# A change to a kernel

A Trainium2 kernel in Tile for eight cores. Each change is traced through the code before it is run; then its result is given, and at the end why.

## The reference

~~~python
import jax, jax.numpy as jnp
from jax import lax
import numpy as np
D_MODEL = 1024
BATCH = 1
SEQ = 1024
DEPTH = 1
CHUNK = 64
D_MIX = D_MODEL
D_HGRN = D_MIX // 2
D_CONV = D_MIX - D_HGRN
HGRN_HEAD_DIM = 128
HGRN_HEADS = D_HGRN // HGRN_HEAD_DIM
CONV_WIDTH = 3
CONV_GROUPS = 8
EPS = 1e-6
IN_COLS = 4 * D_HGRN + 4 * D_CONV
kernel_name = "hgrn2_shortconv_parallel_hybrid"
def rmsnorm(x, g):
    xf = x.astype(jnp.float32)
    y = xf * lax.rsqrt(jnp.mean(xf * xf, axis=-1, keepdims=True) + EPS)
    return (y * g.astype(jnp.float32)).astype(x.dtype)
def grouped_rmsnorm(x, g, n_groups):
    bsz, s, w = x.shape
    xf = x.astype(jnp.float32).reshape(bsz, s, n_groups, w // n_groups)
    y = xf * lax.rsqrt(jnp.mean(xf * xf, axis=-1, keepdims=True) + EPS)
    return (y.reshape(bsz, s, w) * g.astype(jnp.float32)).astype(x.dtype)
def hgrn2_chunkwise(q, log_f, k, v):
    bsz, s, h, dk = q.shape
    dv = v.shape[-1]
    nc = s // CHUNK
    def split(t):
        return t.reshape(bsz, nc, CHUNK, h, t.shape[-1]).transpose(0, 3, 1, 2, 4)
    q, log_f, k, v = (split(t).astype(jnp.float32) for t in (q, log_f, k, v))
    b = jnp.cumsum(log_f, axis=3)
    g = b[..., -1:, :]
    q_dec = q * jnp.exp(b)
    k_inv = k * jnp.exp(-b)
    k_end = k * jnp.exp(g - b)
    causal = jnp.tril(jnp.ones((CHUNK, CHUNK), dtype=bool))
    scores = jnp.einsum('bhnck,bhnsk->bhncs', q_dec, k_inv)
    scores = jnp.where(causal, scores, 0.0)
    o_intra = jnp.einsum('bhncs,bhnsv->bhncv', scores, v)
    chunk_update = jnp.einsum('bhnsk,bhnsv->bhnkv', k_end, v)
    chunk_decay = jnp.exp(g[..., 0, :])
    def step(state, inp):
        dec, upd = inp
        return dec[..., None] * state + upd, state
    s0 = jnp.zeros((bsz, h, dk, dv), jnp.float32)
    _, s_before = lax.scan(step, s0, (jnp.moveaxis(chunk_decay, 2, 0),
                                      jnp.moveaxis(chunk_update, 2, 0)))
    s_before = jnp.moveaxis(s_before, 0, 2)
    o_inter = jnp.einsum('bhnck,bhnkv->bhncv', q_dec, s_before)
    o = o_intra + o_inter
    return o.transpose(0, 2, 3, 1, 4).reshape(bsz, s, h, dv)
def causal_depthwise_conv(u, w):
    c = u.shape[-1]
    return lax.conv_general_dilated(
        u, w.astype(u.dtype)[:, None, :], window_strides=(1,),
        padding=[(CONV_WIDTH - 1, 0)],
        dimension_numbers=('NWC', 'WIO', 'NWC'), feature_group_count=c)
def setup_float32(seed: int = 0) -> dict:
    key = jax.random.key(0)
    ks = jax.random.split(key, 9)
    f32 = jnp.float32
    x = jax.random.normal(ks[0], (BATCH, SEQ, D_MODEL), f32)
    norm_gain = 1.0 + 0.02 * jax.random.normal(ks[1], (DEPTH, D_MODEL), f32)
    w_in = jax.random.normal(ks[2], (DEPTH, D_MODEL, IN_COLS), f32) * D_MODEL ** -0.5
    lb_logits = 1.0 + 0.1 * jax.random.normal(ks[3], (DEPTH + 1, D_HGRN), f32)
    conv_w = jax.random.normal(ks[4], (DEPTH, CONV_WIDTH, D_CONV), f32) * CONV_WIDTH ** -0.5
    hgrn_norm_gain = 1.0 + 0.02 * jax.random.normal(ks[5], (DEPTH, D_HGRN), f32)
    conv_norm_gain = 1.0 + 0.02 * jax.random.normal(ks[6], (DEPTH, D_CONV), f32)
    w_out = jax.random.normal(ks[7], (DEPTH, D_MIX, D_MODEL), f32) * D_MIX ** -0.5
    final_norm_gain = 1.0 + 0.02 * jax.random.normal(ks[8], (D_MODEL,), f32)
    return {"x": x, "norm_gain": norm_gain, "w_in": w_in, "lb_logits": lb_logits,
            "conv_w": conv_w, "hgrn_norm_gain": hgrn_norm_gain,
            "conv_norm_gain": conv_norm_gain, "w_out": w_out,
            "final_norm_gain": final_norm_gain}
def reference_float32(x, norm_gain, w_in, lb_logits, conv_w, hgrn_norm_gain,
              conv_norm_gain, w_out, final_norm_gain):
    bsz, s, _ = x.shape
    lower_bounds = jnp.cumsum(jax.nn.softmax(lb_logits.astype(jnp.float32), axis=0), axis=0)
    splits = [D_HGRN, 2 * D_HGRN, 3 * D_HGRN, 4 * D_HGRN,
              4 * D_HGRN + D_CONV, 4 * D_HGRN + 2 * D_CONV, 4 * D_HGRN + 3 * D_CONV]
    for l in range(DEPTH):
        h = rmsnorm(x, norm_gain[l])
        proj = jnp.einsum('bsd,dc->bsc', h, w_in[l])
        q, f_logit, i_in, z_a, u, gate_b, gate_c, z_b = jnp.split(proj, splits, axis=-1)
        lb = lower_bounds[l]
        f = lb + (1.0 - lb) * jax.nn.sigmoid(f_logit.astype(jnp.float32))
        log_f = jnp.log(f)
        k = 1.0 - f
        hs = (bsz, s, HGRN_HEADS, HGRN_HEAD_DIM)
        o_a = hgrn2_chunkwise(q.reshape(hs), log_f.reshape(hs), k.reshape(hs), i_in.reshape(hs))
        o_a = grouped_rmsnorm(o_a.reshape(bsz, s, D_HGRN).astype(x.dtype),
                              hgrn_norm_gain[l], HGRN_HEADS)
        o_a = o_a * jax.nn.silu(z_a)
        y_b = gate_b * causal_depthwise_conv(gate_c * u, conv_w[l])
        o_b = grouped_rmsnorm(y_b, conv_norm_gain[l], CONV_GROUPS) * jax.nn.silu(z_b)
        mixed = jnp.concatenate([o_a, o_b], axis=-1)
        x = x + jnp.einsum('bsc,cd->bsd', mixed, w_out[l])
    return rmsnorm(x, final_norm_gain)
_drawn_inputs = setup_float32
def setup_float32(seed=0):
    import zlib
    import numpy as np
    out = dict(_drawn_inputs(seed))
    spreads = {}
    factors = {}
    for name, (base, spread) in spreads.items():
        noise = np.random.default_rng([zlib.crc32(name.encode()), seed]).standard_normal(out[name].shape)
        drawn = base * np.exp(spread * noise) if base else spread * noise
        out[name] = __import__('jax').numpy.asarray(drawn.astype(out[name].dtype))
    for name, factor in factors.items():
        out[name] = (out[name] * factor).astype(out[name].dtype)
    return out
def setup_inputs():
    return {k: jnp.asarray(v).astype(jnp.bfloat16) for k, v in setup_float32(0).items()}
def reference(**inputs):
    out = reference_float32(**{k: v.astype(jnp.float32) for k, v in inputs.items()})
    return jax.tree.map(lambda v: v.astype(jnp.bfloat16), out)
~~~

## The kernel

This version passes the check below.

~~~python
import ml_dtypes
import numpy as np
import concourse.bass as bass
import concourse.tile as tile
from concourse import mybir
from concourse.kernels.custom_comms.operand import DstId, remote_transfer
from concourse.libnrt import (
    TRN2_NUM_CORES_PER_NODE,
    PhysicalAddress,
    get_dma_mask_from_physical,
    logical_to_physical_core_id,
)
NODE = TRN2_NUM_CORES_PER_NODE
FP = mybir.dt.float32
BF = mybir.dt.bfloat16
ACT = mybir.ActivationFunctionType
ALU = mybir.AluOpType
P = 128
T = 512
EPS = 1e-6
def input_shard_spec():
    heads = ("core_b", "hbm")
    return {
        "x": (None, "core_a", None),
        "lb_logits": (None, heads),
        "conv_w": (None, None, heads),
        "hgrn_norm_gain": (None, heads),
        "conv_norm_gain": (None, heads),
    }
def _peer(node, lg, rank):
    src = logical_to_physical_core_id(lg, node, trn_type="TRN2")
    dst = logical_to_physical_core_id(lg - lg % 8 + rank, node, trn_type="TRN2")
    pa = PhysicalAddress.from_phys(dst)
    return DstId(rid=pa.rid, pnc=pa.pnc), get_dma_mask_from_physical(src, dst)
def _pick(mask, taken, n):
    free = [e for e in range(16) if (mask & ~taken) >> e & 1][:n]
    assert len(free) == n
    return sum(1 << e for e in free)
def kernel(tc: tile.TileContext, ins: dict, outs: list) -> None:
    nc = tc.nc
    x = ins["x"][0]
    w_in = ins["w_in"][0]
    w_out = ins["w_out"][0]
    out = outs[0][0]
    eye = np.eye(P, dtype=np.float32)
    s = np.arange(P)
    tri = (s[:, None] % 64 <= s[None, :64]).astype(np.float32)
    blk = (s[:, None] // 64 == s[None, :] // 64).astype(np.float32) / 64.0
    ctab = nc.inline_tensor(np.concatenate([eye, tri, blk], axis=1).astype(ml_dtypes.bfloat16), name="ctab")
    with (
        tc.sbuf_pool(name="sb", bufs=1) as sb,
        tc.psum_pool(name="ps", bufs=8) as ps,
    ):
        def bank(shape, dt=FP, name="bank"):
            return ps.tile(shape, dt, name=name, tag="bank")
        E = mybir.EngineType
        ms = tc.manual_schedule(engines={E.Activation, E.PE, E.DVE, E.Pool})
        ms.__enter__()
        nc.scalar.preload_act_table_set("silu_and_others")
        xt = []
        h_t = nc.tensor.partition_id() % 4
        for m in range(4):
            xm = sb.tile([P, 1024], BF, name=f"x{m}")
            nc.sync.dma_start(out=xm[:], in_=x[m * P : (m + 1) * P, :])
            xt.append(xm)
        rows = sb.tile([16, P], BF, name="rows")
        cst = sb.tile([P, 320], BF, name="cst")
        warm = sb.tile([P, T], BF, name="warm")
        nc.vector.memset(rows[:], 0.0)
        nc.vector.memset(warm[:], 0.0)
        nc.scalar.dma_start(out=cst[:], in_=ctab[:, :])
        nc.scalar.dma_start(out=rows[0:8, :], in_=ins["norm_gain"][0].rearrange("(r c) -> r c", c=P))
        nc.scalar.dma_start(out=rows[10:12, :], in_=ins["lb_logits"][:, :])
        nc.gpsimd.dma_start(out=rows[8:9, :], in_=ins["hgrn_norm_gain"][:, :])
        nc.gpsimd.dma_start(out=rows[9:10, :], in_=ins["conv_norm_gain"][:, :])
        nc.gpsimd.dma_start(out=rows[12:15, :], in_=ins["conv_w"][0])
        ident = cst[:, 0:128]
        tri2 = cst[:, 128:192]
        blkones = cst[:, 192:320]
        pid = nc.sync.partition_id()
        h_s = pid % 4
        col = dict(q=0, f=1, i=2, za=3, u=4, b=5, c=6, zb=7)
        w_v = w_in.rearrange("(k p) c -> p k c", p=P)
        W = {g: sb.tile([P, 8, P], BF, name=f"w_{g}") for g in col}
        def load_w(g):
            nc.sync.dma_start(out=W[g][:], in_=w_v[:, :, bass.ds(h_s * P + col[g] * 512, P)])
        for g in ("f", "i", "q", "u", "c"):
            load_w(g)
        wo = sb.tile([P, 8, 1024], BF, name="wo")
        def load_wo(which):
            for n in which:
                row = ((h_g + n % 4) % 4) * P + n // 4 * 512
                nc.gpsimd.dma_start(out=wo[:, n, :], in_=w_out[bass.ds(row, P), :])
        hh = sb.tile([P, 8, 2], BF, name="hh")
        s_in = sb.tile([P, P], BF, name="s_in")
        mix_in = [sb.tile([P, 3, P], BF, name=f"mix_in{i}") for i in range(2)]
        rb = sb.tile([P, 8, 1024], BF, name="rb")
        coll = tc.collective(
            replica_groups=[list(range(8))],
            shared_outs=[hh[:], s_in[:], mix_in[0][:], mix_in[1][:], rb[:]],
            sems=14,
        )
        cc = coll.__enter__()
        sem_x, sem_s = cc.sems[:2]
        sem_m = cc.sems[2:4]
        sem_o = [None] + list(cc.sems[4:11])
        sem_h = [None] + list(cc.sems[11:14])
        def arms():
            for arm in tc.SwitchCoreId([mybir.EngineType.Pool], n=4 * NODE):
                yield arm.node_id_4 & 1, arm.logical, arm.logical % 8
        zero = sb.tile([P, P], BF, name="zero")
        nc.gpsimd.memset(zero[:], 0.0)
        ones = sb.tile([P, P], BF, name="ones")
        nc.vector.memset(ones[:], 1.0 / P)
        unit = sb.tile([P, P], BF, name="unit")
        nc.vector.memset(unit[:], 1.0)
        nhalf = sb.tile([P, 1], FP, name="nhalf")
        nc.gpsimd.memset(nhalf[:], -0.5)
        epst = sb.tile([P, 1], FP, name="epst")
        nc.vector.memset(epst[:], EPS)
        reset = sb.tile([P, 2, P], BF, name="reset")
        nc.vector.memset(reset[:], 1.0)
        nc.vector.memset(reset[:, :, 0:1], 0.0)
        sc = sb.tile([P, 4, P], BF, name="sc")
        nc.vector.memset(sc[:], 0.0)
        par = sb.tile([P, 16], FP, name="par")
        lbd = sb.tile([P, 4], FP, name="lbd")
        nfb = sb.tile([P, 1], FP, name="nfb")
        gain_a, gain_b = par[:, 8:9], par[:, 9:10]
        fa, fb = lbd[:, 2:3], lbd[:, 3:4]
        cw = par[:, 12:15]
        hT = sb.tile([P, 8, T], BF, name="hT")
        ss = sb.tile([P, 8], FP, name="ss")
        rs = sb.tile([P, 4], FP, name="rs")
        diag = [sb.tile([P, P], BF, name=f"diag{m}") for m in range(4)]
        junk = [sb.tile([P, 1024], BF, name=f"junk{m}") for m in range(4)]
        hx = sb.tile([P, 8, 2], BF, name="hx")
        wb = bank([P, T])
        def spin(n):
            for _ in range(n):
                nc.tensor.matmul(wb[:], warm[:, 0:P], warm[:], start=True, stop=True)
        spin(3)
        CUT = 640
        def stat_act(m):
            nc.scalar.activation(junk[m][:, 0:CUT], xt[m][:, 0:CUT], ACT.Square, scale=1.0 / 32, accum_out=ss[:, m : m + 1])
        def stat_dve(m):
            nc.vector.scalar_tensor_tensor(
                junk[m][:, CUT:], xt[m][:, CUT:], 1.0 / 1024, xt[m][:, CUT:], ALU.mult, ALU.mult, accum_out=ss[:, m + 4 : m + 5])
        def stat_end(m):
            c = ss[:, m : m + 1]
            nc.vector.tensor_scalar(c, c, ss[:, m + 4 : m + 5], EPS, ALU.add, ALU.add)
            nc.gpsimd.tensor_tensor(rs[:, m : m + 1], c, nhalf[:], ALU.pow)
        def mkdiag(m):
            nc.vector.tensor_scalar(diag[m][:], ident, rs[:, m : m + 1], None, ALU.mult)
        pp = bank([P, 16], BF)
        def trans(tp, m):
            for k in range(8):
                nc.tensor.matmul(
                    tp[k // 2][:, k % 2, (m % 2) * P : (m % 2 + 1) * P], xt[m][:, k * P : (k + 1) * P], ident, start=True, stop=True)
        def evac_dve(pair, tp, j):
            sl = slice(pair * 256, (pair + 1) * 256)
            nc.vector.tensor_tensor(
                hT[:, 2 * j : 2 * j + 2, sl], tp[j][:], par[:, 2 * j : 2 * j + 2].unsqueeze(2).to_broadcast([P, 2, 256]), ALU.mult)
        def evac_act(pair, tp, j):
            sl = slice(pair * 256, (pair + 1) * 256)
            for i in range(2):
                k = 2 * j + i
                nc.scalar.activation(hT[:, k, sl], tp[j][:, i, :], ACT.Copy, scale=par[:, k : k + 1])
        th = sb.tile([P, T], FP, name="th")
        lf = sb.tile([P, T], FP, name="lf")
        kk = sb.tile([P, T], FP, name="kk")
        b = sb.tile([P, 4, P], FP, name="b")
        be = sb.tile([P, 4, P], FP, name="be")
        enb = sb.tile([P, T], FP, name="enb")
        eb = sb.tile([P, 4, P], FP, name="eb")
        kinv = sb.tile([P, T], BF, name="kinv")
        flat = lambda ap: ap.rearrange("p a c -> p (a c)")
        rsb = sb.tile([P, T], BF, name="rsb")
        tp0 = [bank([P, 2, 256]) for _ in range(4)]
        tp1 = [bank([P, 2, 256]) for _ in range(4)]
        for m in range(2):
            stat_act(m)
            stat_dve(m)
            stat_end(m)
            trans(tp0, m)
        nc.tensor.transpose(pp[:], rows[:], cst[0:16, 0:16])
        stat_act(2)
        stat_dve(2)
        nc.vector.tensor_copy(par[:], pp[:])
        evac_dve(0, tp0, 0)
        evac_act(0, tp0, 2)
        stat_end(2)
        mkdiag(0)
        evac_dve(0, tp0, 1)
        evac_act(0, tp0, 3)
        nc.vector.tensor_sub(lbd[:, 0:1], par[:, 10:11], par[:, 11:12])
        trans(tp1, 2)
        trans(tp1, 3)
        stat_dve(3)
        stat_act(3)
        nc.scalar.activation(lbd[:, 1:2], lbd[:, 0:1], ACT.Tanh, scale=0.5)
        mkdiag(1)
        evac_dve(1, tp1, 0)
        stat_end(3)
        h_g = nc.gpsimd.partition_id() % 4
        evac_act(1, tp1, 2)
        evac_dve(1, tp1, 1)
        evac_act(1, tp1, 3)
        mkdiag(2)
        mkdiag(3)
        nc.vector.tensor_scalar(lbd[:, 2:3], lbd[:, 1:2], 0.25, 0.75, ALU.mult, ALU.add)
        nc.vector.tensor_scalar(lbd[:, 3:4], lbd[:, 1:2], -0.25, 0.25, ALU.mult, ALU.add)
        nc.vector.tensor_scalar(nfb[:], fb, -1.0, None, ALU.mult)
        rs_ps = [bank([P, 256]) for _ in range(2)]
        f_ps = [bank([P, 256]) for _ in range(2)]
        korder = [0, 1, 4, 5, 2, 3, 6, 7]
        def proj_f(hf):
            for k in korder:
                nc.tensor.matmul(f_ps[hf][:], W["f"][:, k, :], hT[:, k, hf * 256 : (hf + 1) * 256], start=(k == 0), stop=(k == 7))
        def rs_rows(hf):
            for m in (2 * hf, 2 * hf + 1):
                nc.tensor.matmul(rs_ps[hf][:, (m % 2) * P : (m % 2 + 1) * P], unit[:], diag[m][:], start=True, stop=True)
        def tanh_f(hf):
            sl = slice(hf * 256, (hf + 1) * 256)
            nc.vector.tensor_tensor(th[:, sl], f_ps[hf][:], rsb[:, sl], ALU.mult)
            nc.scalar.activation(th[:, sl], th[:, sl], ACT.Tanh, scale=0.5)
        def save_rs(hf):
            nc.scalar.copy(rsb[:, hf * 256 : (hf + 1) * 256], rs_ps[hf][:])
        v_ps = bank([P, 4, P])
        def proj_v(ms_):
            for m in ms_:
                for k in range(8):
                    nc.tensor.matmul(v_ps[:, m, :], hT[:, k, m * P : (m + 1) * P], W["i"][:, k, :], start=(k == 0), stop=(k == 7))
        proj_f(0)
        rs_rows(0)
        save_rs(0)
        for k in korder:
            nc.tensor.matmul(f_ps[1][:], W["f"][:, k, :], hT[:, k, 256:], start=(k == 0), stop=(k == 7))
            if k == 3:
                rs_rows(1)
        save_rs(1)
        tanh_f(0)
        proj_v(range(4))
        tanh_f(1)
        nc.vector.tensor_tensor(hx[:], hT[:, :, 510:512], rsb[:, 510:512].unsqueeze(1).to_broadcast([P, 8, 2]), ALU.mult)
        for node, lg, r in arms():
            dst, mask = _peer(node, lg, r ^ 4)
            cc.remote_dma_fused([remote_transfer(
                dst_ids=[dst], dma_engine_mask=_pick(mask, 0, 4), remote_sem=sem_x.sem,
                src=flat(hx[:]) if r < 4 else zero[:, 0:16], dst=flat(hh[:]))])
        nc.vector.memset(W["b"][:, 0, 0:1], 0.0)
        for g in ("b", "za", "zb"):
            load_w(g)
        xr = sb.tile([P, 1024], BF, name="xr")
        nc.sync.dma_start(out=xr[:], in_=x[bass.ds(h_s * P, P), :])
        fg = sb.tile([P, 1024], BF, name="fg")
        nc.sync.dma_start(out=fg[:], in_=ins["final_norm_gain"][None, :].to_broadcast([P, 1024]))
        hn = sb.tile([P, 8, T], BF, name="hn")
        for k in range(4):
            nc.gpsimd.tensor_tensor(hn[:, k, :], hT[:, k, :], rsb[:], ALU.mult)
        cc.wait_inc(sem_x, 4, acquire=[hh[:]])
        load_wo([0, 4])
        def proj_k(acc, g, ks, rhs):
            for k in ks:
                nc.tensor.matmul(acc, W[g][:, k, :], rhs(k), start=(k == 0), stop=(k == 7))
        def raw(k):
            return hT[:, k, :]
        def full(k):
            return hn[:, k, :]
        nc.scalar.preload_act_table_set("natural_log_exp_and_others")
        halves = [(slice(h * 256, (h + 1) * 256), slice(2 * h, 2 * h + 2)) for h in range(2)]
        for sl, s2 in halves:
            nc.scalar.activation(lf[:, sl], th[:, sl], ACT.Ln, bias=fa, scale=fb)
            nc.vector.tensor_scalar(kk[:, sl], th[:, sl], nfb[:], fb, ALU.mult, ALU.add)
        for k in range(4, 8):
            nc.vector.tensor_tensor(hn[:, k, :], hT[:, k, :], rsb[:], ALU.mult)
        v = sb.tile([P, 4, P], BF, name="v")
        for m in range(4):
            nc.scalar.activation(v[:, m, :], v_ps[:, m, :], ACT.Copy, scale=rs[:, m : m + 1])
        q_ps = bank([P, T])
        proj_k(q_ps[:], "q", range(8), raw)
        for sl, s2 in halves:
            nc.vector.tensor_tensor_scan(flat(b[:, s2, :]), flat(reset[:]), lf[:, sl], 0.0, ALU.mult, ALU.add)
            nc.vector.tensor_tensor(be[:, s2, :], b[:, s2, :], b[:, s2, 63:64].to_broadcast([P, 2, P]), ALU.subtract)
        for sl, s2 in halves:
            nc.scalar.activation(enb[:, sl], flat(be[:, s2, :]), ACT.Exp, scale=-1.0)
            nc.vector.tensor_mul(kinv[:, sl], kk[:, sl], enb[:, sl])
        nc.scalar.activation(flat(eb[:]), flat(be[:]), ACT.Exp)
        e63 = sb.tile([P, 4], FP, name="e63")
        nc.scalar.activation(e63[:], b[:, :, 63], ACT.Exp)
        u_p = bank([P, T])
        proj_k(u_p[:], "u", range(8), raw)
        kT_ps = bank([P, 4, P], BF)
        for m in range(4):
            nc.tensor.transpose(kT_ps[:, m, :], kinv[:, m * P : (m + 1) * P], ident)
        c_p = bank([P, T])
        def proj_c(ks):
            for k in ks:
                nc.tensor.matmul(c_p[:], W["c"][:, k, :], hn[:, k, :], start=(k == 4), stop=(k == 3))
        proj_c([4, 5, 6])
        kT = sb.tile([P, 4, P], BF, name="kT")
        nc.scalar.copy(kT[:], kT_ps[:])
        us = sb.tile([P, T], BF, name="us")
        ur = sb.tile([P, T], FP, name="ur")
        nc.scalar.copy(ur[:], u_p[:])
        nc.gpsimd.tensor_tensor(us[:], ur[:], rsb[:], ALU.mult)
        ebr = sb.tile([P, T], FP, name="ebr")
        nc.vector.tensor_mul(ebr[:], flat(eb[:]), rsb[:])
        qd = sb.tile([P, 4, P], BF, name="qd")
        nc.vector.tensor_mul(flat(qd[:]), q_ps[:], ebr[:])
        G = sb.tile([P, 4], FP, name="G")
        nc.vector.tensor_mul(G[:, 0:3], eb[:, 0:3, 127], e63[:, 1:4])
        up = bank([P, 4, P])
        for m in range(4):
            nc.tensor.matmul(up[:, m, :], kT[:, m, :], v[:, m, :], start=True, stop=True)
        proj_c([7, 0, 1, 2, 3])
        X = [None]
        t0 = sb.tile([P, P], FP, name="t0")
        nc.vector.tensor_copy(t0[:], up[:, 0, :])
        tcur = t0[:]
        pf = sb.tile([P, 4], FP, name="pf")
        nc.gpsimd.tensor_copy(pf[:, 0:1], e63[:, 0:1])
        for m in range(3):
            xm = sb.tile([P, P], BF, name=f"X{m + 1}")
            tn = sb.tile([P, P], FP, name=f"t{m + 1}")
            nc.vector.scalar_tensor_tensor(tn[:], tcur, G[:, m : m + 1], up[:, m + 1, :], ALU.mult, ALU.add)
            nc.scalar.activation(xm[:], tcur, ACT.Copy, scale=G[:, m : m + 1])
            X.append(xm)
            tcur = tn[:]
            nc.gpsimd.tensor_tensor(pf[:, m + 1 : m + 2], pf[:, m : m + 1], G[:, m : m + 1], ALU.mult)
        s_end = sb.tile([P, P], BF, name="s_end")
        nc.vector.tensor_scalar(s_end[:], tcur, eb[:, 3, 127:128], None, ALU.mult)
        for node, lg, r in arms():
            dst, mask = _peer(node, lg, r ^ 4)
            cc.remote_dma_fused([remote_transfer(
                dst_ids=[dst], dma_engine_mask=_pick(mask, 0, 8), remote_sem=sem_s.sem,
                src=s_end[:] if r < 4 else zero[:], dst=s_in[:])])
        cc.wait_inc(sem_s, 8, acquire=[s_in[:]])
        sd_ps = bank([P, 4, 64])
        sf_ps = bank([64, 4, 64])
        for m in range(4):
            lo, hi = kinv[:, m * P : m * P + 64], kinv[:, m * P + 64 : (m + 1) * P]
            nc.tensor.matmul(sd_ps[0:64, m, :], lo, qd[:, m, 0:64], start=True, stop=True)
            nc.tensor.matmul(sd_ps[64:128, m, :], hi, qd[:, m, 64:], start=True, stop=True)
            nc.tensor.matmul(sf_ps[:, m, :], lo, qd[:, m, 64:], start=True, stop=True)
        nc.scalar.copy(sc[0:64, :, 64:], sf_ps[:])
        hal = bank([P, 2, 2])
        for gi, g in enumerate(("u", "c")):
            for k in range(8):
                nc.tensor.matmul(hal[:, gi, :], W[g][:, k, :], hh[:, k, :], start=(k == 0), stop=(k == 7))
        hs = sb.tile([P, 2, 2], BF, name="hs")
        nc.scalar.copy(hs[:], hal[:])
        cu = sb.tile([P, T + 2], BF, name="cu")
        nc.gpsimd.tensor_tensor(cu[:, 0:2], hs[:, 0, :], hs[:, 1, :], ALU.mult)
        qf = sb.tile([P, 4, P], BF, name="qf")
        nc.gpsimd.tensor_tensor(qf[:], qd[:], pf[:].unsqueeze(2).to_broadcast([P, 4, P]), ALU.mult)
        load_wo([1, 2, 3, 5, 6, 7])
        nc.vector.tensor_mul(cu[:, 2:], c_p[:], us[:])
        y1 = sb.tile([P, T], FP, name="y1")
        nc.scalar.activation(y1[:], cu[:, 0:T], ACT.Copy, scale=cw[:, 0:1])
        for lo in (0, 64):
            part = slice(lo, lo + 64)
            nc.vector.tensor_tensor(
                sc[part, :, part], sd_ps[part], tri2[part].unsqueeze(1).to_broadcast([64, 4, 64]), ALU.mult)
        y2 = sb.tile([P, T], FP, name="y2")
        nc.vector.scalar_tensor_tensor(y2[:], cu[:, 1 : T + 1], cw[:, 1:2], y1[:], ALU.mult, ALU.add)
        y3 = sb.tile([P, T], FP, name="y3")
        nc.vector.scalar_tensor_tensor(y3[:], cu[:, 2 : T + 2], cw[:, 2:3], y2[:], ALU.mult, ALU.add)
        b_p = bank([P, T])
        proj_k(b_p[:], "b", range(5), full)
        o_ps = bank([P, T])
        for m in range(4):
            nc.tensor.matmul(o_ps[:, m * P : (m + 1) * P], v[:, m, :], sc[:, m, :], start=(m == 0), stop=False, skip_group_check=True)
        for m in range(1, 4):
            nc.tensor.matmul(o_ps[:, m * P : (m + 1) * P], X[m][:], qd[:, m, :], start=False, stop=False, skip_group_check=True)
        nc.tensor.matmul(o_ps[:], s_in[:], flat(qf[:]), start=False, stop=True, skip_group_check=True)
        proj_k(b_p[:], "b", range(5, 8), full)
        sq_a = sb.tile([P, T], BF, name="sq_a")
        nc.scalar.activation(sq_a[:], o_ps[:], ACT.Square)
        yb = sb.tile([P, T], BF, name="yb")
        nc.vector.tensor_mul(yb[:], b_p[:], y3[:])
        sq_b = sb.tile([P, T], BF, name="sq_b")
        nc.vector.tensor_mul(sq_b[:], yb[:], yb[:])
        t_p = [bank([P, 4, g]) for g in (1, 2)]
        r_p = [bank([P, 4, P]) for _ in range(2)]
        za_p = bank([P, T])
        zb_p = [bank([P, 256]) for _ in range(2)]
        lt = [sb.tile([P, 4, g], FP, name=f"lt{g}") for g in (1, 2)]
        rt = [sb.tile([P, 4, g], BF, name=f"rt{g}") for g in (1, 2)]
        rw = [sb.tile([P, 4, g, P // g], BF, name=f"rw{g}") for g in (1, 2)]
        og = sb.tile([P, T], FP, name="og")
        nc.scalar.activation(og[:], o_ps[:], ACT.Copy, scale=gain_a)
        def means(ab):
            sq, col_ = ((sq_a, ones[:, 0:1]), (sq_b, blkones[:, 0:P:64]))[ab]
            for m in range(4):
                nc.tensor.matmul(t_p[ab][:, m, :], sq[:, m * P : (m + 1) * P], col_, start=True, stop=True)
            nc.scalar.activation(lt[ab][:], t_p[ab][:], ACT.Ln, bias=epst[:])
            nc.scalar.activation(rt[ab][:], lt[ab][:], ACT.Exp, scale=-0.5)
            g = ab + 1
            nc.vector.tensor_copy(rw[ab][:], rt[ab][:].unsqueeze(3).to_broadcast([P, 4, g, P // g]))
        def spread(ab):
            for m in range(4):
                nc.tensor.matmul(r_p[ab][:, m, :], flat(rw[ab][:, m]), ident, start=True, stop=True)
        def proj_zb(hf, ks):
            for k in ks:
                nc.tensor.matmul(
                    zb_p[hf][:], W["zb"][:, k, :], hn[:, k, hf * 256 : (hf + 1) * 256], start=(k == 0), stop=(k == 7))
        proj_k(za_p[:], "za", range(1), full)
        means(0)
        proj_k(za_p[:], "za", range(1, 5), full)
        means(1)
        spread(0)
        proj_k(za_p[:], "za", range(5, 8), full)
        proj_zb(0, range(4))
        spread(1)
        proj_zb(0, range(4, 8))
        proj_zb(1, range(8))
        on = [sb.tile([P, T], BF, name=f"on{ab}") for ab in range(2)]
        sz_b = sb.tile([P, T], BF, name="sz_b")
        mix = [sb.tile([P, T], BF, name=f"mix{h}") for h in range(2)]
        def send_mix(ab):
            for node, lg, r in arms():
                tr, taken = [], 0
                for slot in range(3):
                    j = (r - slot - 1) % 4
                    dst, mask = _peer(node, lg, (r & 4) + j)
                    m = _pick(mask, taken, 4)
                    taken |= m
                    tr.append(remote_transfer(
                        dst_ids=[dst], dma_engine_mask=m, remote_sem=sem_m[ab].sem,
                        src=mix[ab][:, j * P : (j + 1) * P], dst=mix_in[ab][:, slot, :]))
                cc.remote_dma_fused(tr)
        nc.vector.tensor_mul(on[0][:], og[:], flat(r_p[0][:]))
        nc.vector.scalar_tensor_tensor(on[1][:], yb[:], gain_b, flat(r_p[1][:]), ALU.mult, ALU.mult)
        nc.scalar.preload_act_table_set("silu_and_others")
        sz_a = sb.tile([P, T], BF, name="sz_a")
        for hf in range(2):
            sl = slice(hf * 256, (hf + 1) * 256)
            nc.scalar.activation(sz_a[:, sl], za_p[:, sl], ACT.Silu)
            nc.vector.tensor_mul(mix[0][:, sl], on[0][:, sl], sz_a[:, sl])
        send_mix(0)
        for hf in range(2):
            sl = slice(hf * 256, (hf + 1) * 256)
            nc.scalar.activation(sz_b[:, sl], zb_p[hf][:], ACT.Silu)
            nc.vector.tensor_mul(mix[1][:, sl], on[1][:, sl], sz_b[:, sl])
        send_mix(1)
        nc.scalar.preload_act_table_set("natural_log_exp_and_others")
        pid_a = nc.scalar.partition_id()
        for ab in range(2):
            cc.wait_inc(sem_m[ab], 12, acquire=[mix_in[ab][:]])
        y = sb.tile([P, 1024], BF, name="y")
        yss = sb.tile([P, 9], FP, name="yss")
        yj = sb.tile([P, 1024], BF, name="yj")
        yo = sb.tile([P, 1024], BF, name="yo")
        cols = [slice(n * 256, (n + 1) * 256) for n in range(4)]
        acc = [bank([P, c.stop - c.start]) for c in cols]
        for a, c in zip(acc, cols):
            nc.tensor.matmul(a[:], ident, xr[:, c], start=True, stop=False)
        for ab in range(2):
            for a, c in zip(acc, cols):
                nc.tensor.matmul(a[:], mix[ab][:, bass.ds(h_t * P, P)], wo[:, 4 * ab, c], start=False, stop=False)
        for a, c in zip(acc, cols):
            for h in range(3):
                nc.tensor.matmul(a[:], mix_in[0][:, h, :], wo[:, 1 + h, c], start=False, stop=False)
        for n, (a, c) in enumerate(zip(acc, cols)):
            for h in range(3):
                nc.tensor.matmul(a[:], mix_in[1][:, h, :], wo[:, 5 + h, c], start=False, stop=(h == 2))
            nc.scalar.activation(yj[:, c], a[:], ACT.Square, accum_out=yss[:, n : n + 1])
        def gain(n):
            nc.vector.tensor_tensor(y[:, cols[n]], acc[n][:], fg[:, cols[n]], ALU.mult)
        gain(0)
        nc.vector.tensor_scalar(yss[:, 4:5], yss[:, 0:1], 1.0 / 1024, EPS, ALU.mult, ALU.add)
        gain(1)
        for n in (1, 2):
            nc.vector.scalar_tensor_tensor(yss[:, 4 + n : 5 + n], yss[:, n : n + 1], 1.0 / 1024, yss[:, 3 + n : 4 + n], ALU.mult, ALU.add)
        gain(2)
        gain(3)
        nc.scalar.activation(yss[:, 7:8], yss[:, 3:4], ACT.Ln, scale=1.0 / 1024, bias=yss[:, 6:7])
        nc.scalar.activation(yss[:, 8:9], yss[:, 7:8], ACT.Exp, scale=-0.5)
        lr = [slice(0, 512), slice(512, 1024)]
        for c in lr:
            nc.vector.tensor_scalar(yo[:, c], y[:, c], yss[:, 8:9], None, ALU.mult)
        ms.__exit__(None, None, None)
        via = {6: 3, 7: 5}
        back = {3: 6, 5: 7}
        for node, lg, r in arms():
            if r == 0:
                for k in (1, 2, 3):
                    for c, sem in zip(lr, (sem_h[k], sem_o[k])):
                        cc.wait_inc(sem, 16, acquire=[rb[:, k, c]])
                for k in range(4, 8):
                    cc.wait_inc(sem_o[k], 16 if k == 6 else 8, acquire=[rb[:, k, :]])
            else:
                def send(to, n, src, slot, sem):
                    dst, mask = _peer(node, lg, to)
                    cc.remote_dma_fused([remote_transfer(
                        dst_ids=[dst], dma_engine_mask=_pick(mask, 0, n), remote_sem=sem.sem, src=src, dst=slot)])
                if r < 4:
                    for c, sem in zip(lr, (sem_h[r], sem_o[r])):
                        send(0, 16, yo[:, c], rb[:, r, c], sem)
                else:
                    send(via.get(r, 0), 16 if r == 7 else 8, yo[:], rb[:, r, :], sem_o[r])
                if r in back:
                    k = back[r]
                    cc.wait_inc(sem_o[k], 8 if r == 3 else 16, acquire=[rb[:, k, :]])
                    send(0, 16 if r == 3 else 8, rb[:, k, :], rb[:, k, :], sem_o[k])
        coll.__exit__(None, None, None)
        def store(eng, idx, k, c, src):
            eng.dma_start(out=out[k * P : (k + 1) * P, c], in_=src, cond=(idx == 0))
        full_row = slice(0, 1024)
        sp, act = (nc.sync, pid), (nc.scalar, pid_a)
        store(*sp, 0, lr[0], yo[:, lr[0]])
        store(*act, 0, lr[1], yo[:, lr[1]])
        for q, k, n in ((sp, 1, 0), (act, 1, 1), (sp, 2, 0), (act, 3, 0), (sp, 4, 2), (act, 2, 1), (sp, 3, 1), (act, 5, 2), (sp, 6, 2), (act, 7, 2)):
            c = (lr + [full_row])[n]
            store(*q, k, c, rb[:, k, c])
~~~

## The check

Each version is built for the chip and then run in the instruction-level simulator with its race detector on. The run must end, and the outputs must be finite and agree with the reference within bounds. A version can fail by a data race, a semaphore race, a deadlock, NaN or inf, wrong values, a read of memory that it has not written, or a refusal by the build. The simulator fills memory that was never written with NaN and refuses most reads of bytes that still belong to an earlier tile. Tile gives a tile its slot at its first write; tiles of one tag take their slots in the order in which the code first writes them, while other ready work may be reordered; a deadlock over slots is found when the kernel is built.

## Change 1, to the kernel above

~~~diff
--- before.py
+++ after.py
@@ -91,24 +91,23 @@
             for n in which:
                 row = ((h_g + n % 4) % 4) * P + n // 4 * 512
                 nc.gpsimd.dma_start(out=wo[:, n, :], in_=w_out[bass.ds(row, P), :])
-        hh = sb.tile([P, 8, 2], BF, name="hh")
-        s_in = sb.tile([P, P], BF, name="s_in")
+        s_in = sb.tile([P, P + 2], BF, name="s_in")
         mix_in = [sb.tile([P, 3, P], BF, name=f"mix_in{i}") for i in range(2)]
         rb = sb.tile([P, 8, 1024], BF, name="rb")
         coll = tc.collective(
             replica_groups=[list(range(8))],
-            shared_outs=[hh[:], s_in[:], mix_in[0][:], mix_in[1][:], rb[:]],
-            sems=14,
+            shared_outs=[s_in[:], mix_in[0][:], mix_in[1][:], rb[:]],
+            sems=13,
         )
         cc = coll.__enter__()
-        sem_x, sem_s = cc.sems[:2]
-        sem_m = cc.sems[2:4]
-        sem_o = [None] + list(cc.sems[4:11])
-        sem_h = [None] + list(cc.sems[11:14])
+        sem_s = cc.sems[0]
+        sem_m = cc.sems[1:3]
+        sem_o = [None] + list(cc.sems[3:10])
+        sem_h = [None] + list(cc.sems[10:13])
         def arms():
             for arm in tc.SwitchCoreId([mybir.EngineType.Pool], n=4 * NODE):
                 yield arm.node_id_4 & 1, arm.logical, arm.logical % 8
-        zero = sb.tile([P, P], BF, name="zero")
+        zero = sb.tile([P, P + 2], BF, name="zero")
         nc.gpsimd.memset(zero[:], 0.0)
         ones = sb.tile([P, P], BF, name="ones")
         nc.vector.memset(ones[:], 1.0 / P)
@@ -134,7 +133,6 @@
         rs = sb.tile([P, 4], FP, name="rs")
         diag = [sb.tile([P, P], BF, name=f"diag{m}") for m in range(4)]
         junk = [sb.tile([P, 1024], BF, name=f"junk{m}") for m in range(4)]
-        hx = sb.tile([P, 8, 2], BF, name="hx")
         wb = bank([P, T])
         def spin(n):
             for _ in range(n):
@@ -242,13 +240,6 @@
         tanh_f(0)
         proj_v(range(4))
         tanh_f(1)
-        nc.vector.tensor_tensor(hx[:], hT[:, :, 510:512], rsb[:, 510:512].unsqueeze(1).to_broadcast([P, 8, 2]), ALU.mult)
-        for node, lg, r in arms():
-            dst, mask = _peer(node, lg, r ^ 4)
-            cc.remote_dma_fused([remote_transfer(
-                dst_ids=[dst], dma_engine_mask=_pick(mask, 0, 4), remote_sem=sem_x.sem,
-                src=flat(hx[:]) if r < 4 else zero[:, 0:16], dst=flat(hh[:]))])
-        nc.vector.memset(W["b"][:, 0, 0:1], 0.0)
         for g in ("b", "za", "zb"):
             load_w(g)
         xr = sb.tile([P, 1024], BF, name="xr")
@@ -258,7 +249,6 @@
         hn = sb.tile([P, 8, T], BF, name="hn")
         for k in range(4):
             nc.gpsimd.tensor_tensor(hn[:, k, :], hT[:, k, :], rsb[:], ALU.mult)
-        cc.wait_inc(sem_x, 4, acquire=[hh[:]])
         load_wo([0, 4])
         def proj_k(acc, g, ks, rhs):
             for k in ks:
@@ -328,8 +318,9 @@
             X.append(xm)
             tcur = tn[:]
             nc.gpsimd.tensor_tensor(pf[:, m + 1 : m + 2], pf[:, m : m + 1], G[:, m : m + 1], ALU.mult)
-        s_end = sb.tile([P, P], BF, name="s_end")
-        nc.vector.tensor_scalar(s_end[:], tcur, eb[:, 3, 127:128], None, ALU.mult)
+        s_end = sb.tile([P, P + 2], BF, name="s_end")
+        nc.vector.tensor_mul(s_end[:, P:], c_p[:, T - 2 :], us[:, T - 2 :])
+        nc.vector.tensor_scalar(s_end[:, 0:P], tcur, eb[:, 3, 127:128], None, ALU.mult)
         for node, lg, r in arms():
             dst, mask = _peer(node, lg, r ^ 4)
             cc.remote_dma_fused([remote_transfer(
@@ -344,28 +335,26 @@
             nc.tensor.matmul(sd_ps[64:128, m, :], hi, qd[:, m, 64:], start=True, stop=True)
             nc.tensor.matmul(sf_ps[:, m, :], lo, qd[:, m, 64:], start=True, stop=True)
         nc.scalar.copy(sc[0:64, :, 64:], sf_ps[:])
-        hal = bank([P, 2, 2])
-        for gi, g in enumerate(("u", "c")):
-            for k in range(8):
-                nc.tensor.matmul(hal[:, gi, :], W[g][:, k, :], hh[:, k, :], start=(k == 0), stop=(k == 7))
-        hs = sb.tile([P, 2, 2], BF, name="hs")
-        nc.scalar.copy(hs[:], hal[:])
         cu = sb.tile([P, T + 2], BF, name="cu")
-        nc.gpsimd.tensor_tensor(cu[:, 0:2], hs[:, 0, :], hs[:, 1, :], ALU.mult)
         qf = sb.tile([P, 4, P], BF, name="qf")
         nc.gpsimd.tensor_tensor(qf[:], qd[:], pf[:].unsqueeze(2).to_broadcast([P, 4, P]), ALU.mult)
         load_wo([1, 2, 3, 5, 6, 7])
         nc.vector.tensor_mul(cu[:, 2:], c_p[:], us[:])
         y1 = sb.tile([P, T], FP, name="y1")
-        nc.scalar.activation(y1[:], cu[:, 0:T], ACT.Copy, scale=cw[:, 0:1])
+        nc.scalar.activation(y1[:], cu[:, 2:], ACT.Copy, scale=cw[:, 2:3])
         for lo in (0, 64):
             part = slice(lo, lo + 64)
             nc.vector.tensor_tensor(
                 sc[part, :, part], sd_ps[part], tri2[part].unsqueeze(1).to_broadcast([64, 4, 64]), ALU.mult)
         y2 = sb.tile([P, T], FP, name="y2")
-        nc.vector.scalar_tensor_tensor(y2[:], cu[:, 1 : T + 1], cw[:, 1:2], y1[:], ALU.mult, ALU.add)
         y3 = sb.tile([P, T], FP, name="y3")
-        nc.vector.scalar_tensor_tensor(y3[:], cu[:, 2 : T + 2], cw[:, 2:3], y2[:], ALU.mult, ALU.add)
+        def taps(c0, c1):
+            for i, (src, dst) in enumerate(((y1, y2), (y2, y3))):
+                nc.vector.scalar_tensor_tensor(
+                    dst[:, c0:c1], cu[:, 1 - i + c0 : 1 - i + c1], cw[:, 1 - i : 2 - i], src[:, c0:c1], ALU.mult, ALU.add)
+        taps(2, T)
+        nc.vector.tensor_copy(cu[:, 0:2], s_in[:, P:])
+        taps(0, 2)
         b_p = bank([P, T])
         proj_k(b_p[:], "b", range(5), full)
         o_ps = bank([P, T])
@@ -373,7 +362,7 @@
             nc.tensor.matmul(o_ps[:, m * P : (m + 1) * P], v[:, m, :], sc[:, m, :], start=(m == 0), stop=False, skip_group_check=True)
         for m in range(1, 4):
             nc.tensor.matmul(o_ps[:, m * P : (m + 1) * P], X[m][:], qd[:, m, :], start=False, stop=False, skip_group_check=True)
-        nc.tensor.matmul(o_ps[:], s_in[:], flat(qf[:]), start=False, stop=True, skip_group_check=True)
+        nc.tensor.matmul(o_ps[:], s_in[:, 0:P], flat(qf[:]), start=False, stop=True, skip_group_check=True)
         proj_k(b_p[:], "b", range(5, 8), full)
         sq_a = sb.tile([P, T], BF, name="sq_a")
         nc.scalar.activation(sq_a[:], o_ps[:], ACT.Square)
@@ -385,6 +374,8 @@
         r_p = [bank([P, 4, P]) for _ in range(2)]
         za_p = bank([P, T])
         zb_p = [bank([P, 256]) for _ in range(2)]
+        cols = [slice(n * 256, (n + 1) * 256) for n in range(4)]
+        acc = [bank([P, 256]) for c in cols]
         lt = [sb.tile([P, 4, g], FP, name=f"lt{g}") for g in (1, 2)]
         rt = [sb.tile([P, 4, g], BF, name=f"rt{g}") for g in (1, 2)]
         rw = [sb.tile([P, 4, g, P // g], BF, name=f"rw{g}") for g in (1, 2)]
@@ -407,6 +398,8 @@
                     zb_p[hf][:], W["zb"][:, k, :], hn[:, k, hf * 256 : (hf + 1) * 256], start=(k == 0), stop=(k == 7))
         proj_k(za_p[:], "za", range(1), full)
         means(0)
+        for n in (0, 1):
+            nc.scalar.copy(acc[n][:], xr[:, cols[n]])
         proj_k(za_p[:], "za", range(1, 5), full)
         means(1)
         spread(0)
@@ -431,13 +424,15 @@
                         src=mix[ab][:, j * P : (j + 1) * P], dst=mix_in[ab][:, slot, :]))
                 cc.remote_dma_fused(tr)
         nc.vector.tensor_mul(on[0][:], og[:], flat(r_p[0][:]))
-        nc.vector.scalar_tensor_tensor(on[1][:], yb[:], gain_b, flat(r_p[1][:]), ALU.mult, ALU.mult)
+        for n in (2, 3):
+            nc.vector.tensor_copy(acc[n][:], xr[:, cols[n]])
         nc.scalar.preload_act_table_set("silu_and_others")
         sz_a = sb.tile([P, T], BF, name="sz_a")
         for hf in range(2):
             sl = slice(hf * 256, (hf + 1) * 256)
             nc.scalar.activation(sz_a[:, sl], za_p[:, sl], ACT.Silu)
             nc.vector.tensor_mul(mix[0][:, sl], on[0][:, sl], sz_a[:, sl])
+        nc.vector.scalar_tensor_tensor(on[1][:], yb[:], gain_b, flat(r_p[1][:]), ALU.mult, ALU.mult)
         send_mix(0)
         for hf in range(2):
             sl = slice(hf * 256, (hf + 1) * 256)
@@ -452,19 +447,15 @@
         yss = sb.tile([P, 9], FP, name="yss")
         yj = sb.tile([P, 1024], BF, name="yj")
         yo = sb.tile([P, 1024], BF, name="yo")
-        cols = [slice(n * 256, (n + 1) * 256) for n in range(4)]
-        acc = [bank([P, c.stop - c.start]) for c in cols]
-        for a, c in zip(acc, cols):
-            nc.tensor.matmul(a[:], ident, xr[:, c], start=True, stop=False)
         for ab in range(2):
             for a, c in zip(acc, cols):
-                nc.tensor.matmul(a[:], mix[ab][:, bass.ds(h_t * P, P)], wo[:, 4 * ab, c], start=False, stop=False)
+                nc.tensor.matmul(a[:], mix[ab][:, bass.ds(h_t * P, P)], wo[:, 4 * ab, c], start=False, stop=False, skip_group_check=True)
         for a, c in zip(acc, cols):
             for h in range(3):
-                nc.tensor.matmul(a[:], mix_in[0][:, h, :], wo[:, 1 + h, c], start=False, stop=False)
+                nc.tensor.matmul(a[:], mix_in[0][:, h, :], wo[:, 1 + h, c], start=False, stop=False, skip_group_check=True)
         for n, (a, c) in enumerate(zip(acc, cols)):
             for h in range(3):
-                nc.tensor.matmul(a[:], mix_in[1][:, h, :], wo[:, 5 + h, c], start=False, stop=(h == 2))
+                nc.tensor.matmul(a[:], mix_in[1][:, h, :], wo[:, 5 + h, c], start=False, stop=(h == 2), skip_group_check=True)
             nc.scalar.activation(yj[:, c], a[:], ACT.Square, accum_out=yss[:, n : n + 1])
         def gain(n):
             nc.vector.tensor_tensor(y[:, cols[n]], acc[n][:], fg[:, cols[n]], ALU.mult)
~~~

### Trace

1. The diff in order.
 - `hh`, `hx`, the `sem_x` exchange, its Pool wait and the `W["b"]` memset go. `s_in`, `zero` and `s_end` grow to `[P, P + 2]`. `sems` falls from 14 to 13.
 - `s_end[:, P:]` receives the last two columns of `c_p * us`.
 - `hal`, `hs` and the Pool product into `cu[:, 0:2]` go. `cu[:, 0:2]` is now copied from `s_in[:, P:]`, and the convolution taps run in reverse order in two column ranges.
 - The `o_ps` matmul uses `s_in[:, 0:P]`.
 - `acc` is created earlier under tag "bank". `acc[0]` and `acc[1]` are filled by ScalarE after `means(0)`, `acc[2]` and `acc[3]` by VectorE after `on[0]`. `on[1]` moves below the first SiLU loop.
 - The identity matmul with `start=True` into each `acc` goes. The remaining matmuls keep `start=False` and gain `skip_group_check=True`.

2. Semaphore indices: `sem_s` is 0, `sem_m` is 1:3, `sem_o` is 3:10 (seven), `sem_h` is 10:13 (three). The total is 1 + 2 + 7 + 3 = 13, which equals `sems=13`. The state send still picks 8 engines and `wait_inc(sem_s, 8, ...)` expects 8. This closes.

3. Do the send and receive shapes agree? The source is `s_end[:]` for r < 4 and `zero[:]` otherwise, each 130 columns, and `s_in` is 130 columns. `zero` is memset whole. `s_end[:, P:]` has 2 columns and `s_end[:, 0:P]` has 128, so every byte is written before the send. `c_p` is finished by `proj_c([7, 0, 1, 2, 3])`, whose k = 3 carries `stop`, and `us` comes from Pool earlier. The VectorE product reads one PSUM input, `c_p`, and one SBUF input. It is legal.

4. Is the halo the right quantity? Column t + 2 of `cu` is `c_p * us` at t, so the sender's columns 510 and 511 belong in the receiver's `cu[:, 0:2]`, in that order. Ranks 4 to 7 receive the data from r ^ 4, and ranks 0 to 3 receive zero, the causal padding. The value replaces the `hal` product.

5. Taps: `y1` is `cu[:, 2:]` times `cw[:, 2:3]`. For i = 0 the source slice is `1 + c0 : 1 + c1` with `cw[:, 1:2]`. For i = 1 it is `c0 : c1` with `cw[:, 0:1]`. `taps(2, T)` reads `cu` from column 2 up, none of it halo. `taps(0, 2)` reads `cu` columns 1:3 and then 0:2, after the copy. `y3` is covered as 2:512 and 0:2. The same sum results.

6. Removed waits: the `W["b"]` memset only placed a write before its load. The load still writes all of `W["b"]` before `proj_k(b_p...)`. `hn` and `load_wo([0, 4])` did not consume `hh`. `h_g` is still set before `load_wo`. `s_in` is read by VectorE after the acquiring wait, under the same tile name.

7. Are the seed copies legal operands? Each writes fp32 to PSUM, a 4-byte type, from bf16 `xr` in SBUF on ScalarE or VectorE. Legal.

8. What does the first matmul into `acc` now do? The first is `mix[ab][...]`, `wo[:, 4 * ab, c]`, with `start=False`. The PSUM page of the Trainium skill says ScalarE and VectorE writes neither set nor clear the has_written bits. A matmul without the start flag adds where the bit is set and overwrites where it is clear, so only a zero seed is safe either way. The seed here is the residual `xr`. The result hangs on the bits left by the previous tenant of each physical bank, in columns 0:256.

9. Which tenants leave those bits set? The same page says a start matmul clears the whole 2 KiB bank over the quadrants written, then sets only its own columns.
 - `c_p`, `u_p`, `q_ps` and `za_p`: one group 512 wide, all columns set. `b_p` likewise.
 - `up`: four `start=True` matmuls of 128 columns. After m = 0 bits 0:128 are set; m = 1 clears them and sets 128:256; after m = 3 only 384:512 remain. Columns 0:256 are clear.
 - `r_p[0]`, `r_p[1]`: the same shape and flags, only 384:512 set.
 - `sd_ps`: in each half only 192:256 set at the end. `t_p[0]`: only column 3. `t_p[1]`: only columns 6:8.
 The passing kernel relies on this clearing itself: `o_ps` starts only at m = 0 and lets m = 1 to 3 overwrite.

10. Which bank does each `acc` get? First writes near the end, numbered from `wb` = 1: 15 `v_ps`, 16 `q_ps`, 17 `u_p`, 18 `kT_ps`, 19 `c_p`, 20 `up`, 21 `sd_ps`, 22 `sf_ps`, 23 `b_p`, 24 `o_ps`, 25 `za_p`, 26 `t_p[0]`, 27 `acc[0]`, 28 `acc[1]`, 29 `t_p[1]`, 30 `r_p[0]`, 31 `zb_p[0]`, 32 `r_p[1]`, 33 `zb_p[1]`, 34 `acc[2]`, 35 `acc[3]`. Taking the oldest released bank, 27 follows `c_p` (bits set, seed kept) and 28 follows `up` (bits clear in 0:256). The first matmul into `acc[1]` then overwrites the residual.

11. Could another choice of free bank save all four? At 34 and 35 in code order the live tiles are `acc[0]`, `acc[1]`, `za_p`, both `zb_p` and `r_p[1]`, six of eight. Two banks remain: the one `r_p[0]` has just released, and one other. `acc[2]` and `acc[3]` take both, so one of them inherits 384:512 and loses its seed. An early SiLU freeing `za_p` or `zb_p` first could alter that, and `acc[1]` would also need luck.

12. Can the slots deadlock? The eight tiles of step 11 fit exactly if any free bank may be taken. Under strict rotation, 35 would want the bank of 27, `acc[0]`, which is read last by `gain(0)`, behind the `acc[3]` copy on VectorE. The Tile allocator takes slots from a free pool, so this remains a lesser possibility.

13. Size of the effect: where the seed is lost, 256 output columns miss x, which has unit spread. The row mean square changes too, so the final norm is off in every column. All values stay finite.

14. Forecast: halo, tap order and semaphore counts close. The non-zero seed under `start=False` is met by clear bits in at least one bank on nearly any allocation, giving finite wrong values. A slot deadlock ranks second.

Verdict before the run: it gives wrong values (chance of passing: 6 in 100).

### Result

The version gave wrong values.

~~~text
AssertionError: relative error 8.823982e-01 > 2e-2
assert 0.8823982240142548 < 0.02
~~~

## Trying a fix

Steps 8 to 10 found it: the relative error 8.823982e-01, against 2e-2, fits `xr` seeds overwritten where inherited bits are clear. A repair must set the bits across columns 0:256 of each `acc`; the identity matmul with `start=True` does this and writes the seed at once.

~~~diff
--- before.py
+++ after.py
@@ -400,5 +400,5 @@
         means(0)
         for n in (0, 1):
-            nc.scalar.copy(acc[n][:], xr[:, cols[n]])
+            nc.tensor.matmul(acc[n][:], ident, xr[:, cols[n]], start=True, stop=False)
         proj_k(za_p[:], "za", range(1, 5), full)
         means(1)
@@ -426,5 +426,5 @@
         nc.vector.tensor_mul(on[0][:], og[:], flat(r_p[0][:]))
         for n in (2, 3):
-            nc.vector.tensor_copy(acc[n][:], xr[:, cols[n]])
+            nc.tensor.matmul(acc[n][:], ident, xr[:, cols[n]], start=True, stop=False)
         nc.scalar.preload_act_table_set("silu_and_others")
         sz_a = sb.tile([P, T], BF, name="sz_a")
@@ -450,11 +450,11 @@
         for ab in range(2):
             for a, c in zip(acc, cols):
-                nc.tensor.matmul(a[:], mix[ab][:, bass.ds(h_t * P, P)], wo[:, 4 * ab, c], start=False, stop=False, skip_group_check=True)
+                nc.tensor.matmul(a[:], mix[ab][:, bass.ds(h_t * P, P)], wo[:, 4 * ab, c], start=False, stop=False)
         for a, c in zip(acc, cols):
             for h in range(3):
-                nc.tensor.matmul(a[:], mix_in[0][:, h, :], wo[:, 1 + h, c], start=False, stop=False, skip_group_check=True)
+                nc.tensor.matmul(a[:], mix_in[0][:, h, :], wo[:, 1 + h, c], start=False, stop=False)
         for n, (a, c) in enumerate(zip(acc, cols)):
             for h in range(3):
-                nc.tensor.matmul(a[:], mix_in[1][:, h, :], wo[:, 5 + h, c], start=False, stop=(h == 2), skip_group_check=True)
+                nc.tensor.matmul(a[:], mix_in[1][:, h, :], wo[:, 5 + h, c], start=False, stop=(h == 2))
             nc.scalar.activation(yj[:, c], a[:], ACT.Square, accum_out=yss[:, n : n + 1])
         def gain(n):
~~~

Each seed now clears its bank's bits, sets columns 0:256 and writes `xr`, so every later matmul adds. The group is regular again and keeps its group check. First writes keep their order, and the readers that free banks for `acc[2]` and `acc[3]` need neither seed, so a slot deadlock is unlikely. The remaining risk is a fault in the halo or taps that the lost residual hid; steps 2 to 6 found none. Chance of passing: 91 in 100.

The patched version passed the check.

The run confirms that the seed was the fault and that the early `acc` tiles build without deadlock; it was not run on a chip. The patch cures the fault but gives up seeding by ScalarE and VectorE. "A repair must set the bits" is too strong: adding `xr` after accumulation would also do. A `start=True` matmul of the zeroed `warm` into columns 0:256 before each copy would set the bits and keep the copies. Neither alternative was run. No run tested the restored group checks alone.

## Why change 1 failed

The rule that decides the case is from the Trainium skill's PSUM page: ScalarE and VectorE writes leave the written-bits alone, and a matmul without the start flag adds only where a bit is set.

Before the change, the identity matmul of `xr` put the residual in through TensorE and set those bits itself.

A chip would be harmed too: the page measured this on trn2 and says no error is raised. Not run.

The trace in hindsight. The forecast was right. Step 8 decided it, with step 9's bit counts.

Step 10 is false by its own rule: "Taking the oldest released bank, 27 follows `c_p`" and "28 follows `up`". On VectorE the last read of `up` (the m = 2 `scalar_tensor_tensor`) precedes the last read of `c_p`, `nc.vector.tensor_mul(cu[:, 2:], c_p[:], us[:])`, so `up` is released first. The actual banks are unprinted, so step 10 rests on a guess about the allocator; the finding does not need it, because step 11, taking the tiles in code order, counts six live tiles and `r_p[0]`'s bank among the two left.

Step 1 is also wrong to call the removed `cc.wait_inc(sem_x, 4, acquire=[hh[:]])` a Pool wait. By default that call only declares a coming count and holds no engine; this core's later accesses of `hh` wait for it. The forecast does not turn on this.

The result settles step 12's doubt: the build produced a program that ran, so there was no slot deadlock.

To carry over. When a change replaces a `start=True` matmul seed by a ScalarE or VectorE write of a non-zero value under `start=False` matmuls, check that earlier matmuls left the written-bits set in all of those columns, in every quadrant written, of that bank; a fresh pool tile does not guarantee it.
